# A change to a kernel

A Trainium2 kernel in raw Bass. Each change is traced through the code before it is run; then its result is given, and at the end why.

## The inputs

From the reference program:

~~~python
D_MODEL = 2048
BATCH = 1
SEQ = 256
DEPTH = 2
MIX_WIDTH = D_MODEL
SWA_WIDTH = MIX_WIDTH // 2
DN_WIDTH = MIX_WIDTH - SWA_WIDTH
HEAD_DIM = 64
N_Q_HEADS = SWA_WIDTH // HEAD_DIM
KV_GROUP = 8
N_KV_HEADS = N_Q_HEADS // KV_GROUP
WINDOW = 128
BLOCK = 128
ROPE_THETA = 10000.0
DN_HEAD_DIM = 128
DN_HEADS = DN_WIDTH // DN_HEAD_DIM
CONV_WIDTH = 4
CHUNK = 64
N_EXPERTS = 16
N_GROUPS = 4
EXPERTS_PER_GROUP = N_EXPERTS // N_GROUPS
TOP_K = 2
D_EXPERT = D_MODEL // 4
ALPHA = (2 * DEPTH) ** 0.25
BETA_INIT = (8 * DEPTH) ** -0.25
LN_EPS = 1e-5
RMS_EPS = 1e-6
SWA_KV_DIM = N_KV_HEADS * HEAD_DIM
DN_QKV_DIM = 3 * DN_WIDTH
PROJ_SIZES = (SWA_WIDTH, SWA_KV_DIM, SWA_KV_DIM, DN_QKV_DIM, DN_WIDTH, DN_HEADS, DN_HEADS)
PROJ_DIM = sum(PROJ_SIZES)
kernel_name = "hymba_swa_sink_gdn_grouped_moe_deepnorm"
_drawn_inputs = setup_inputs
def setup_inputs(seed: int = 0) -> dict:
    key = jax.random.key(seed)
    ks = jax.random.split(key, 20)
    f32 = jnp.float32
    def nrm(k, shape, scale):
        return jax.random.normal(k, shape, f32) * scale
    x = nrm(ks[0], (BATCH, SEQ, D_MODEL), 1.0)
    positions = jnp.broadcast_to(jnp.arange(SEQ, dtype=jnp.int32), (BATCH, SEQ))
    w_in = nrm(ks[1], (DEPTH, D_MODEL, PROJ_DIM), D_MODEL ** -0.5)
    attn_sinks = nrm(ks[2], (DEPTH, N_Q_HEADS), 0.5)
    conv_w = nrm(ks[3], (DEPTH, CONV_WIDTH, DN_QKV_DIM), CONV_WIDTH ** -0.5)
    a_log = jnp.log(jax.random.uniform(ks[4], (DEPTH, DN_HEADS), f32, 1.0, 16.0))
    dt = jnp.exp(jax.random.uniform(ks[5], (DEPTH, DN_HEADS), f32, math.log(1e-3), math.log(1e-1)))
    dt_bias = dt + jnp.log(-jnp.expm1(-dt))
    dn_norm_w = 1.0 + nrm(ks[6], (DEPTH, DN_HEAD_DIM), 0.02)
    w_out = nrm(ks[7], (DEPTH, MIX_WIDTH, D_MODEL), MIX_WIDTH ** -0.5 * BETA_INIT)
    ln1_g = 1.0 + nrm(ks[8], (DEPTH, D_MODEL), 0.02)
    ln1_b = nrm(ks[9], (DEPTH, D_MODEL), 0.02)
    router_w = nrm(ks[10], (D_MODEL, N_EXPERTS), D_MODEL ** -0.5)
    router_bias = nrm(ks[11], (N_EXPERTS,), 0.01)
    w_gate = nrm(ks[12], (DEPTH, N_EXPERTS, D_MODEL, D_EXPERT), D_MODEL ** -0.5)
    w_up = nrm(ks[13], (DEPTH, N_EXPERTS, D_MODEL, D_EXPERT), D_MODEL ** -0.5)
    w_down = nrm(ks[14], (DEPTH, N_EXPERTS, D_EXPERT, D_MODEL), D_EXPERT ** -0.5 * BETA_INIT)
    ln2_g = 1.0 + nrm(ks[15], (DEPTH, D_MODEL), 0.02)
    ln2_b = nrm(ks[16], (DEPTH, D_MODEL), 0.02)
    return {"x": x, "positions": positions, "w_in": w_in, "attn_sinks": attn_sinks,
            "conv_w": conv_w, "a_log": a_log, "dt_bias": dt_bias, "dn_norm_w": dn_norm_w,
            "w_out": w_out, "ln1_g": ln1_g, "ln1_b": ln1_b, "router_w": router_w,
            "router_bias": router_bias, "w_gate": w_gate, "w_up": w_up, "w_down": w_down,
            "ln2_g": ln2_g, "ln2_b": ln2_b}
def setup_inputs(seed=0):
    import zlib
    import numpy as np
    out = dict(_drawn_inputs(seed))
    spreads = {}
    factors = {'attn_sinks': 4.108, 'dn_norm_w': 3.969}
    for name, (base, spread) in spreads.items():
        noise = np.random.default_rng([zlib.crc32(name.encode()), seed]).standard_normal(out[name].shape)
        drawn = base * np.exp(spread * noise) if base else spread * noise
        out[name] = jnp.asarray(drawn.astype(out[name].dtype))
    for name, factor in factors.items():
        out[name] = (out[name] * factor).astype(out[name].dtype)
    return out
~~~

## The kernel

This version passes the check below. Parts that the changes do not touch are left out, as marked.

~~~python
from contextlib import ExitStack
import numpy as np
import concourse.bass as bass
from concourse import mybir
F32 = mybir.dt.float32
F32R = mybir.dt.float32r
I32 = mybir.dt.int32
ACT = mybir.ActivationFunctionType
ALU = mybir.AluOpType
AX = mybir.AxisListType
P = 128
WINDOW = 128
# ... lines 13 to 22 left out
        self.sem, self.per = sem, per
# ... lines 24 to 44 left out
def trunk(nc, x_in, positions, w_in, attn_sinks, conv_w, a_log, dt_bias, dn_norm_w, w_out, ln1_g, ln1_b,
          router_w, router_bias, w_gate, w_up, w_down, ln2_g, ln2_b, out):
    depth, D, proj_dim = w_in.shape
    T = x_in.shape[1]
    NT = T // P
    KC = D // P
# ... lines 51 to 66 left out
    PANEL = 512
# ... lines 68 to 78 left out
    N_OUT = D // PANEL
# ... lines 80 to 93 left out
    DVE_FINAL = [(0, 0, 512), (0, 512, 1024), (1, 0, 512), (1, 512, 1024), (1, 1024, 1536), (1, 1536, 1792)]
# ... lines 95 to 104 left out
    LEAD = EXP_SLOTS + EXTRA_SLOTS
    LEAD_SLOTS = list(range(1, 8)) + list(range(9, LEAD)) + [0, 8]
    BIG_HOMES, BIG_PIECES = EXP_SLOTS // 2, PAIR_PIECES // 2
    LEAD_PAIRS = 4
    LEAD_PIECES = LEAD_PAIRS * PAIR_PIECES
    FIRST_ONCE = (12, 13, 14, 15, 7)
    LEAD_HOME = {g: LEAD + i for i, g in enumerate(FIRST_ONCE)}
    LEAD_HOME.update(zip([g for g in range(LEAD + FIRST) if g not in FIRST_ONCE], LEAD_SLOTS))
    lead_last = {home: g for g, home in LEAD_HOME.items()}
    for g in range(LEAD + FIRST, LEAD_PIECES):
        late = g >= LEAD_PIECES - EXP_SLOTS
        usable = [home for home in range(LEAD + FIRST) if 3 * late <= home < LEAD or (LEAD <= home < LEAD + 2 and g < PAIR_PIECES + 16 and lead_last[home] < PAIR_PIECES)]
        LEAD_HOME[g] = min(usable, key=lambda home: lead_last[home])
        lead_last[LEAD_HOME[g]] = g
    LEAD_USES = [sum(home == s for home in LEAD_HOME.values()) for s in range(LEAD + FIRST)]
    assert all(uses <= 2 * LEAD_PAIRS for uses in LEAD_USES)
    PAIR_COUNTED = PAIR_PIECES - 2
    assert MIX_PIECES % RING == 0 and PAIR_PIECES == 2 * EXP_SLOTS
    MIX_USES = MIX_PIECES // RING
    GATHER_TURNS = ((0, 1), (2,), (3,), ())
    LEVELS = P.bit_length() - 1
    N_FLAGS = 3 * n_exp
    AB_AT, TAPS_AT, COLS_AT = T, T + 64, T + 64 + 12 * n_dn
    assert COLS_AT + 2 * depth * KC <= PANEL
    ctx = ExitStack()
    with ctx:
        def sb(name, shape, dt=F32):
            return ctx.enter_context(nc.sbuf_tensor(name, shape, dt))
        def signal(name, per):
            return Signal(ctx.enter_context(nc.semaphore(name)), per)
        ring = sb("ring", [P, RING + 2, PIECE])
        x_nat = sb("x_nat", [P, NT, D])
        x_t = sb("x_t", [P, KC * T])
        xT = x_t[:, :].rearrange("p (c t) -> p c t", c=KC)
        spare = ring[:, RING:RING + 2, :].rearrange("p r n -> p (r n)")
        def combined(m, which):
            at = (m % 2) * 6 * HW + which * 2 * HW
            return spare[:, at:at + 2 * HW].rearrange("p (a n) -> p a n", a=2)
        mix_acc = sb("mix_acc", [P, KC * T])
        mixT = mix_acc[:, :].rearrange("p (c t) -> p c t", c=KC)
        acc = mix_acc[:, :].rearrange("p (t d) -> p t d", t=NT)
        region_a = sb("region_a", [P, 7168])
        region_a_at = nc.sbuf_base - 4 * 7168
        probs = region_a[:, 0:6144].rearrange("p (h k) -> p h k", h=n_q)
        def dn_mat(i):
            return region_a[:, i * 1024:(i + 1) * 1024].rearrange("p (t h c) -> p t h c", t=NT, h=HALF)
        decay, l_t, a_t = (dn_mat(i) for i in range(3))
        inv_t = dn_mat(4)
        BLK = P // 2
        blocks = [slice(0, BLK), slice(BLK, P)]
        def dn_blocks(at):
            return region_a[:, at:at + 512].rearrange("p (t h c) -> p t h c", t=NT, h=HALF)
        inv_c, invt_c, masked = dn_blocks(3072), dn_blocks(3584), dn_blocks(5120)
        act_n = region_a[:, 0:PANEL]
        hid_n = region_a[:, PANEL:2 * PANEL]
        hid_t = region_a[:, 2 * PANEL:3 * PANEL].rearrange("p (f s) -> p f s", f=FC)
        y_hi = nc.alloc_sbuf_tensor_at("y_hi", [P, D], F32R, offset=region_a_at + 4 * 1792)
        y_lo = nc.alloc_sbuf_tensor_at("y_lo", [P, D], F32R, offset=region_a_at + 4 * (1792 + D))
# ... lines 163 to 168 stand in the diff
        kv_w = region_b[:, PIECE:PIECE + KC * 2 * kv_dim].rearrange("p (k n) -> p k n", k=KC)
        assert PIECE + KC * 2 * kv_dim <= 6144
        qkv_t = region_b[:, :].rearrange("p (f w h t) -> p f w h t", f=2, w=3, h=HALF)
        region_cd = sb("region_cd", [P, 2 * NT * q_dim])
        def sums_at(ap):
            return ap.rearrange("p (c t) -> p c t", t=P)
        x_sums = [sums_at(mix_acc[:, KC // 2 * T:KC // 2 * T + 1024]), sums_at(mix_acc[:, KC // 2 * T + 1024:]),
                  sums_at(region_a[:, 6144:7168]), sums_at(spare[:, 12 * HW:12 * HW + 1024])]
        mix_sums = [sums_at(x_t[:, n * 1024:(n + 1) * 1024]) for n in range(4)]
        first_product = sb("first_product", [P, HW])
        def corner(src, row, col, lo, hi):
            v = src[:, 2 * lo:2 * hi, row * P:(row + 1) * P].rearrange("p (c e) t -> p c e t", e=2)
            return v[:, :, col, :]
        region_c = region_cd[:, 0:NT * q_dim]
        q_rot = region_c[:, :].rearrange("p (t n) -> p t n", t=NT)
        z_act = q_rot
        region_d = region_cd[:, NT * q_dim:]
        q_t = region_d[:, :].rearrange("p (c t) -> p c t", t=T)
        o_nat = region_d[:, :].rearrange("p (t n) -> p t n", t=NT)
        ln_par = region_cd[:, 0:2 * D].rearrange("p (g d) -> p g d", g=2)
        slot_gate = sb("slot_gate", [P, 1])
        ln_tmp = region_a[:, 0:D]
        ln1_par = region_a[:, D:3 * D].rearrange("p (g d) -> p g d", g=2)
        turn_gate = sb("turn_gate", [P, 2 * P + 4])
        gate_col = turn_gate[:, P:P + 4].rearrange("p (t e) -> p t e", t=NT)
        rot_slot = sb("rot_slot", [P, PIECE])
        k_rot = rot_slot[:, 2 * PANEL:3 * PANEL].rearrange("p (t v u d) -> p t v u d", t=NT, v=n_kv, u=2)
        v_nat = sb("v_nat", [P, NT, n_kv * HEAD_DIM])
        k_t = rot_slot[:, 3 * PANEL:].rearrange("p (v t) -> p v t", v=n_kv)
        v_rot = rot_slot[:, 0:2 * PANEL]
        rot_a = v_rot[:, 0:PANEL]
        rot_b = v_rot[:, PANEL:2 * PANEL]
        conv_y = conv_sq[:, 0:2 * PANEL].rearrange("p (a c) -> p a c", a=2)
        square = conv_sq[:, 2 * PANEL:].rearrange("p (a c) -> p a c", a=2)
        prob_t = sb("prob_t", [P, 4, 3 * P])
        prob_flat = prob_t[:, :, :].rearrange("p a c -> p (a c)")
        xg_half = [region_a[:, 6144:7168], prob_flat[:, 0:1024]]
        w_ab = prob_flat[:, 0:KC * 32].rearrange("p (k n) -> p k n", k=KC)
        ab_part = prob_flat[:, KC * 32:KC * 32 + T]
        logit_part = prob_flat[:, 0:2 * P].rearrange("p (t s) -> p t s", t=NT)
        pick2 = prob_flat[:, 1024:1024 + 2 * P].rearrange("p (t s) -> p t s", t=NT)
        v_beta = v_rot[:, :].rearrange("p (t h c) -> p t h c", t=NT, h=HALF)
        k_in = conv_y[:, 0, :].rearrange("p (h c) -> p h c", h=HALF)
        k_out = conv_y[:, 1, :].rearrange("p (h c) -> p h c", h=HALF)
        squares = [square[:, 0, :], square[:, 1, :], rot_a, rot_b]
        norm_rows = square[:, 0, :]
        v_new = square[:, :, :].rearrange("p t (h c) -> p t h c", h=HALF)
        def w_t(h):
            return prob_t[:, h // 2, (h % 2) * P:(h % 2 + 1) * P]
        def state(h):
            return prob_t[:, 2 + h // 2, (h % 2) * P:(h % 2 + 1) * P]
        ident = sb("ident", [P, P])
        tri = sb("tri", [P, P])
        tri_strict = sb("tri_strict", [P, P])
        ones = sb("ones", [P, P])
        level_mask = sb("level_mask", [P, LEVELS - 1, BLK])
        pair_mask = sb("pair_mask", [P, BLK])
        ident_c = sb("ident_c", [P, BLK])
        level_full = region_a[:, 0:LEVELS * P].rearrange("p (v c) -> p v c", v=LEVELS)
        pair_full = region_a[:, LEVELS * P:(LEVELS + 1) * P]
        win_mask = sb("win_mask", [P, 3 * P])
        slot_id = sb("slot_id", [P, P])
        before = sb("before", [P, EPG, EPG])
# ... lines 232 to 267 left out
        stats = sb("stats", [P, NT, D // PANEL, 6])
# ... lines 269 to 287 left out
        bank = [ctx.enter_context(nc.psum_tensor(f"bank{i}", [P, PANEL], F32)) for i in range(8)]
# ... lines 289 to 406 left out
        scat_put = signal("scat_put", 8)
# ... lines 408 to 414 left out
        hi_ready = signal("hi_ready", 4)
        y_ready = signal("y_ready", 4)
# ... lines 417 to 439 left out
        lead_slot += [region_a[:, n * PIECE:(n + 1) * PIECE] for n in (1, 2, 0)]
# ... lines 441 to 447 left out
        def _(pool):
# ... lines 449 to 462 left out
            pool.sem_inc(consts.sem, 1)
# ... lines 464 to 545 left out
            for i, (t, lo, hi) in enumerate(POOL_FINAL):
                part = x_nat[:, t, lo:hi]
                g, b = (ln_par[:, w, lo:hi] for w in range(2))
# ... lines 549 to 553 left out
        def _(sp):
# ... lines 555 to 559 left out
            for t in range(NT):
                for h in range(2):
                    cols = slice(h * D // 2, (h + 1) * D // 2)
                    sp.dma_start(x_nat[:, t, cols], x_in[0, t * P:(t + 1) * P, cols]).then_inc(x_loaded[t][h].sem, 16)
# ... lines 564 to 638 left out
            for l in range(depth):
# ... lines 640 to 648 left out
                for n, (i, j) in enumerate(ORDER):
# ... lines 650 to 657 left out
                    if (i, j) == (1, 3):
                        sp.wait_ge(layer_open.sem, layer_open.at(l, 4))
                        sp.sem_inc(open_seen.sem, 1)
# ... lines 661 to 694 left out
                sp.sem_inc(route_seen.sem, 1)
# ... lines 696 to 707 left out
            def store(t, lo, hi):
                sp.dma_start(out[0, t * P:(t + 1) * P, lo:hi], x_nat[:, t, lo:hi]).then_inc(stored.sem, 16)
# ... lines 710 to 720 left out
        def _(pe):
            pe.wait_ge(consts.sem, 1)
            def transposes(g, src, dst):
                for j in range(4):
                    last = pe.transpose(dst[:, j * P:(j + 1) * P], src(j), ident[:, :])
                return last
# ... lines 727 to 732 left out
            for l in range(depth):
# ... lines 734 to 847 left out
                def fast_panel(i, lo=0, hi=28):
# ... lines 849 to 853 left out
                    for j, name in units[lo:hi]:
# ... lines 855 to 1026 left out
                for half in range(2):
# ... lines 1028 to 1076 left out
                    for lev in range(LEVELS - 1):
                        if lev:
                            pe.wait_ge(inv_ready.sem, inv_ready.at(l, n_inv + lev))
                        pe.sem_inc(blocks_seen.sem, 1)
# ... lines 1081 to 1085 left out
                        if lev:
                            pe.wait_ge(masked_ready.sem, masked_ready.at(l, n_tlt + lev))
                            pe.sem_inc(blocks_seen.sem, 1)
# ... lines 1089 to 1097 left out
                    pe.sem_inc(blocks_seen.sem, 1)
# ... lines 1099 to 1105 left out
                    pe.sem_inc(blocks_seen.sem, 1)
# ... lines 1107 to 1159 left out
                    pe.wait_ge(rout_loaded.sem, 32)
                for g in range(4):
                    pe.wait_ge(xt_act.sem, xt_act.at(l, 4 + g + 1))
                    m = router(0, g)
                m.then_inc(part_done.sem, 1)
                spin(5, 3)
                for g in range(4, 7):
                    pe.wait_ge(ln_done.sem, ln_done.at(l, g + 1))
                    if g == 6:
                        pe.wait_ge(xt_act.sem, xt_act.at(l, 5))
                    turn_x(g, 1, bank[XT_BANKS[1][g]])
                pe.wait_ge(part_read.sem, part_read.at(l, 1))
                pe.wait_ge(xt_act.sem, xt_act.at(l, 9))
                router(1, 0)
                pe.wait_ge(ln_done.sem, ln_done.at(l, 8))
                turn_x(7, 1, bank[XT_BANKS[1][7]])
                for g in (1, 2):
                    pe.wait_ge(xt_act.sem, xt_act.at(l, 9 + g))
                    router(1, g)
                pe.wait_ge(xt_dve.sem, xt_dve.at(l, 5))
                router(1, 3).then_inc(part_done.sem, 1)
                for t in range(NT):
                    pe.wait_ge(part_read.sem, part_read.at(l, t + 1))
                    m = pe.matmul(bank[5][:, 64 + t * n_exp:64 + (t + 1) * n_exp], logit_part[:, t, :],
                                  sum_groups[:, :], start=True, stop=True)
                m.then_inc(logit_done.sem, 1)
                spin(6, 13)
                pe.wait_ge(member_ready.sem, member_ready.at(l, 1))
                member = r[:, 4]
                pe.matmul(bank[5][:, 0:n_exp], tri_strict[:, :], member[:, 0, :], start=True, stop=True)
                pe.matmul(bank[5][:, n_exp:2 * n_exp], tri_strict[:, :], member[:, 1, :], start=True, stop=False)
                pe.matmul(bank[5][:, n_exp:2 * n_exp], ones[:, :], member[:, 0, :], start=False, stop=True)
                pe.matmul(bank[5][:, 2 * n_exp:3 * n_exp], ones[:, :], member[:, 0, :], start=True, stop=False)
                pe.matmul(bank[5][:, 2 * n_exp:3 * n_exp], ones[:, :], member[:, 1, :], start=False, stop=True)\
                    .then_inc(rank_done.sem, 1)
                def gather(q, b):
                    if b == 3:
                        pe.wait_ge(gather_read.sem, gather_read.at(q, 1))
                    for j in range(4):
                        for t in range(NT):
                            c = 4 * b + j
                            m = pe.matmul(bank[GATHER_BANKS[b]][:, j * P:(j + 1) * P],
                                          x_nat[:, t, c * P:(c + 1) * P], pick2[:, t, :],
                                          start=(t == 0), stop=(t == NT - 1))
                    m.then_inc(gather_done.sem, 1)
                def scatter(i, pieces=range(8)):
                    for n in pieces:
                        t, c = n // 4, n % 4
                        if n >= 6:
                            pe.wait_ge(scat_added.sem, scat_added.at(i + l, 1 if n == 6 else 5))
                        pe.matmul(bank[SCATTER_BANKS[n]][:, :], scat[:, t, :], y_hi[:, c * PANEL:(c + 1) * PANEL],
                                  start=True, stop=False)
                        pe.matmul(bank[SCATTER_BANKS[n]][:, :], scat[:, t, :], y_lo[:, c * PANEL:(c + 1) * PANEL],
                                  start=False, stop=True).then_inc(scat_put.sem, 1)
                spin(6, 4)
                def residual(t, c):
                    return pe.matmul(bank[4 * t + c][:, :], ident[:, :], acc[:, t, c * PANEL:(c + 1) * PANEL],
                                     start=True, stop=False)
# ... lines 1218 to 1228 stand in the diff
                            .then_inc(scat_put.sem, 1)
                def down_by_column(q, here, weights):
                    for m, c in enumerate(DOWN_ORDER):
                        n = 16 + 2 * m
                        if m == 1:
                            pe.wait_ge(scat_ready.sem, q + (l + 2))
                            pe.wait_ge(scat_added.sem, scat_added.at(q + l, 8))
                            residual(0, DOWN_ORDER[3]).then_inc(ring_free.sem, 2)
                        here(n)
                        here(n + 1)
                        pe.wait_ge(scat_added.sem, scat_added.at(q + l, c + 1 if c else 7))
                        for f in range(FC):
                            if m == 3 and f == 2:
                                column_out(q, 2)
                            for e in range(2):
                                rows = slice(e * SLOTS, (e + 1) * SLOTS)
                                mm = pe.matmul(bank[4 + c][rows, :], hid_t[:, f, rows],
                                               weights(n + e)[:, f * PANEL:(f + 1) * PANEL],
                                               start=(f == 0), stop=(f == FC - 1))
                        mm.then_inc(down_done.sem, 1)
                        if m in (1, 2):
                            column_out(q, m - 1)
                    column_out(q, 3)
                def pair_turn(q, turn=4, last=False):
                    first = turn == 0
                    uses = q * 2 if turn == LEAD_PAIRS else pairs0 * 2
                    if l or turn == 4:
                        uses = pe.snap(uses)
                    def weights(n):
                        if turn < LEAD_PAIRS:
                            return lead_home(turn * PAIR_PIECES + n)[0]
                        if last:
                            return exp_slot[n % EXP_SLOTS]
                        return big_home[(n // 4 * 2 + n % 2) % BIG_HOMES][:, n // 2 % 2 * PIECE:(n // 2 % 2 + 1) * PIECE]
                    def here(n):
                        if turn == 4 and not last:
                            if n // 2 % 2 == 0:
                                m = n // 4 * 2 + n % 2
                                pe.wait_ge(landed[2 * (m % BIG_HOMES)].sem, (uses + (m // BIG_HOMES + 1)) * 16)
                            return
                        if turn == LEAD_PAIRS:
                            home = n % EXP_SLOTS
                            use = n // EXP_SLOTS + 1
                        else:
                            g = turn * PAIR_PIECES + n
                            home, use = LEAD_HOME[g], len(lead_before(g)) + 1
                        if home < EXP_SLOTS and home % 2 == 0:
                            pe.wait_ge(landed[home].sem, (uses + use) * 16)
                        else:
                            pe.wait_ge(lead_landed[home].sem, lead_landed[home].at(l, use + 2 * LEAD_PAIRS * (turn == LEAD_PAIRS)) * 16)
                    if not first:
                        pe.wait_ge(scat_ready.sem, q + (l + 1))
                        pe.wait_ge(scat_added.sem, scat_added.at(q + (l - 1), 8))
                    pe.wait_ge(pick2_ready.sem, q + (l + 1))
                    for w in range(2):
                        for j in range(4):
                            n = 8 * w + 2 * j
                            if w == 0:
# ... lines 1287 to 1310 left out
                    if first:
                        m.then_inc(scat_put.sem, 8)
                    pe.wait_ge(y_ready.sem, (q + (l + 1)) * 4)
# ... lines 1314 to 1324 left out
                    if last:
# ... lines 1326 to 1343 left out
                    if turn == LEAD_PAIRS - 1:
                        pe.wait_ge(scat_added.sem, scat_added.at(q + l, 8))
                        for home in range(EXP_SLOTS):
                            pe.sem_inc(landed[home].sem, 16 * (2 * LEAD_PAIRS - LEAD_USES[home]))
# ... lines 1348 to 1357 left out
                pair_turn(last_pair, last=True)
        @block.scalar
        def _(act):
            act.wait_ge(consts.sem, 1)
            def take_x(layer, t, groups=(0, 1)):
                for g in [4 * t + i for i in groups]:
                    act.wait_ge(xt_done.sem, xt_done.at(layer, g + 1))
                    src = bank[XT_BANKS[0][g]]
                    if layer == 0:
                        m = act.activation(xT[:, g % 4 * 4:g % 4 * 4 + 4, t * P:(t + 1) * P],
                                           src[:, :].rearrange("p (c t) -> p c t", c=4), ACT.Copy)
# ... lines 1369 to 1375 left out
            for t in range(NT):
                act.wait_ge(x_loaded[t][0].sem, 16)
                act.sem_inc(layer_open.sem, 2)
                take_x(0, t)
            for l in range(depth):
                s = Steps(act, act_steps, l)
                def read_x(g, rnd, src):
                    t, c = g // 4, 4 * (g % 4)
                    act.wait_ge(xt_done.sem, xt_done.at(l, 8 * rnd + g + 1))
                    act.activation(xT[:, c:c + 4, t * P:(t + 1) * P],
                                   src[:, :].rearrange("p (c t) -> p c t", c=4), ACT.Copy).then_inc(xt_act.sem, 1)
# ... lines 1387 to 1390 left out
                def copy_first(f):
# ... lines 1392 to 1394 left out
                    act.activation(first_product[:, :], bank[FAST_BANKS[FAST[f]][0]][:, 0:HW], ACT.Copy)\
                        .then_inc(fast_copied.sem, 1)
                def read_q(g):
                    act.wait_ge(tq_done.sem, tq_done.at(l, g + 2))
                    act.activation(q_t[:, g // 2 * 4:g // 2 * 4 + 4, g % 2 * P:(g % 2 + 1) * P],
                                   bank[(6, 7, 5, 6)[g]][:, :].rearrange("p (c t) -> p c t", c=4), ACT.Copy)\
                        .then_inc(tq_read.sem, 1)
                act.wait_ge(tq_done.sem, tq_done.at(l, 1))
                act.activation(k_t[:, :, :].rearrange("p v t -> p (v t)"), bank[5][:, :], ACT.Copy)\
# ... lines 1404 to 1407 left out
                act.activation(ab_part, bank[4][:, 0:T], ACT.Copy).then_inc(ab_part_read.sem, 1)
# ... lines 1409 to 1446 left out
                for h in range(n_q):
# ... lines 1448 to 1450 left out
                    act.activation(prob_t[:, h % 4, :], bank[4 + h % 2][:, 0:3 * P], ACT.Copy)\
# ... lines 1452 to 1460 left out
                act.activation(gate_rows_t[:, :], bank[7][:, 0:P], ACT.Copy).then_inc(rows_read.sem, 1)
# ... lines 1462 to 1480 left out
                for half in range(2):
# ... lines 1482 to 1487 left out
                        silu_z0()
                        silu_z1()
                    act.wait_ge(u0_done.sem, u0_done.at(l, half + 1))
                    s.do(act.activation(prob_t[:, 0:2, 0:2 * P], bank[7][:, :].rearrange("p (a c) -> p a c", a=2), ACT.Copy))
                    act.activation(v_new[:, 0].rearrange("p h c -> p (h c)"), bank[4][:, :], ACT.Copy)\
                        .then_inc(v0_ready.sem, 1)
                    act.wait_ge(s_done.sem, s_done.at(l, half + 1))
                    s.do(act.activation(o_nat[:, 0, half * PANEL:(half + 1) * PANEL], bank[5][:, :], ACT.Copy))
                    act.activation(prob_t[:, 2:4, 0:2 * P], bank[6][:, :].rearrange("p (a c) -> p a c", a=2), ACT.Copy)\
                        .then_inc(s_ready.sem, 1)
                    rms_root(half, 0)
                    act.wait_ge(v1_done.sem, v1_done.at(l, half + 1))
                    act.activation(v_new[:, 1].rearrange("p h c -> p (h c)"), bank[4][:, :], ACT.Copy)\
                        .then_inc(v1_ready.sem, 1)
                    rms_root(half, 1)
                    for t in range(NT):
                        act.wait_ge(to_done.sem, to_done.at(l, 2 * half + t + 1))
                        c = q_dim // P + half * HALF
                        act.activation(mixT[:, c:c + HALF, t * P:(t + 1) * P],
                                       bank[4 + t][:, :].rearrange("p (c t) -> p c t", c=4), ACT.Copy)\
                            .then_inc(to_read.sem, 1)
                copy_first(3)
                for t in range(NT):
                    act.wait_ge(var_ready.sem, var_ready.at(l, t + 1))
                    act.activation(ln_s[:, 0, t:t + 1], mean_var[:, t, 1:2], ACT.Sqrt, bias=eps_dn[:, 2:3])\
                        .then_inc(ln_sqrt.sem, 1)
                for g in range(7):
                    read_x(g, 1, bank[XT_BANKS[1][g]])
                    if g in (3, 6):
                        if g == 6:
                            act.activation(exp_zero[:, :], zero[:, :], ACT.Exp)
                        act.wait_ge(part_done.sem, part_done.at(l, g // 4 + 1))
                        act.activation(logit_part[:, g // 4, :], bank[4][:, g // 4 * P:(g // 4 + 1) * P], ACT.Copy)\
                            .then_inc(part_read.sem, 1)
                act.wait_ge(logit_done.sem, logit_done.at(l, 1))
                act.activation(r[:, 0].rearrange("p t e -> p (t e)"), bank[5][:, 64:64 + NT * n_exp],
                               ACT.Exp, scale=-1.0)\
                    .then_inc(logit_exp.sem, 1)
                act.sem_inc(scat_ready.sem, 1)
                act.sem_inc(y_ready.sem, 4)
                pairs0 = pairs1 if l else 0
                def gather_out(n):
                    for b in range(4):
                        act.wait_ge(gather_done.sem, gather_done.at(n, b + 1))
                        act.activation(xg_half[b // 2][:, b % 2 * PANEL:(b % 2 + 1) * PANEL],
                                       bank[GATHER_BANKS[b]][:, :], ACT.Copy).then_inc(gather_read.sem, 1)
                gather_out(pairs0)
                act.wait_ge(moe_open.sem, l + 1)
                pairs1 = act.value_load(pairs[0:1, bass.ds(l + 1, 1)], min_val=n_exp // 2, max_val=depth * TURNS // 2)
                def pair_turn(q, last, first=False):
                    if first:
                        act.wait_ge(route_ready.sem, l + 1)
                    act.wait_ge(gateup_done.sem, q * 2 + 1)
                    act.activation(act_n, bank[2][:, :], ACT.Silu).then_inc(silu_ready.sem, 1)
                    act.wait_ge(hidt_done.sem, q + 1)
                    act.activation(hid_t[:, :, :].rearrange("p f s -> p (f s)"), bank[2][:, :], ACT.Copy)\
                        .then_inc(hidt_read.sem, 1)
                    act.wait_ge(scat_put.sem, scat_put.at(q + l, 8))
                    for e in range(2):
                        rows = slice(e * SLOTS, (e + 1) * SLOTS)
                        act.activation(slot_gate[rows, :], bank[0][rows, P + e:P + e + 1], ACT.Copy)
                    turned = bank[0][:, 0:2 * (P + 2)].rearrange("p (t c) -> p t c", t=NT)[:, :, 0:P]
                    act.activation(scat, turned, ACT.Copy).then_inc(scat_ready.sem, 1)
# ... lines 1551 to 1557 stand in the diff
                last_pair = act.value_load(last_pairs[0:1, bass.ds(l, 1)], min_val=n_exp // 2 - 1,
                                           max_val=depth * TURNS // 2)
                pair_turn(pairs0, False, first=True)
                with act.Fori(pairs0 + 1, last_pair) as q:
                    pair_turn(act.snap(q * 1), False)
                pair_turn(last_pair, True)
                def root_of(t):
                    act.wait_ge(var_ready.sem, var_ready.at(l, 2 + t + 1))
                    act.activation(ln_s[:, 0, t:t + 1], mean_var[:, t, 1:2], ACT.Sqrt, bias=eps_dn[:, 2:3])\
                        .then_inc(ln_sqrt.sem, 1)
                def normalise(t, lo, hi):
                    c = lo // PANEL
                    return act.activation(x_nat[:, t, lo:hi], bank[4 * t + c][:, lo % PANEL:(hi - 1) % PANEL + 1], ACT.Identity,
                                          scale=ln_s[:, 1, t:t + 1], bias=ln_s[:, 2, t:t + 1])
                for t in range(NT):
                    if t == 0 or l == depth - 1:
                        root_of(t)
                    act.wait_ge(shift_ready.sem, shift_ready.at(l, t + 1))
                    if l == depth - 1:
                        for tile, lo, hi in POOL_FINAL:
                            if tile == t:
                                normalise(t, lo, hi).then_inc(final_norm.sem, 1)
                        continue
                    for c in range(2):
                        normalise(t, c * PANEL, (c + 1) * PANEL).then_inc(layer_open.sem, 1)
                    take_x(l + 1, t, (0,))
                    if t == 0:
                        root_of(1)
                    take_x(l + 1, t, (1,))
                s.close()
        @block.vector
        def _(dve):
            tt, ts, stt = dve.tensor_tensor, dve.tensor_scalar, dve.scalar_tensor_tensor
            dve.sem_inc(ring_free.sem, EXP_SLOTS)
            dve.wait_ge(consts.sem, 1)
            def take_x(layer, g):
                t, c0 = g // 4, 4 * (g % 4)
                dve.wait_ge(xt_done.sem, xt_done.at(layer, g + 1))
                src = bank[XT_BANKS[0][g]]
                if layer == 0:
                    m = dve.tensor_copy(xT[:, c0:c0 + 4, t * P:(t + 1) * P], src[:, :].rearrange("p (c t) -> p c t", c=4))
                else:
                    for j in range(4):
                        c = c0 + j
                        m = ts(xT[:, c, t * P:(t + 1) * P], src[:, j * P:(j + 1) * P],
                               ln2_cols[:, 0, layer - 1, c:c + 1], ln2_cols[:, 1, layer - 1, c:c + 1],
                               ALU.mult, ALU.add)
                m.then_inc(xt_dve.sem, 1)
            for t in range(NT):
                dve.wait_ge(x_loaded[t][1].sem, 16)
                dve.sem_inc(layer_open_dve.sem, 2)
                for g in (4 * t + 2, 4 * t + 3):
                    take_x(0, g)
            for l in range(depth):
                s = Steps(dve, dve_steps, l)
                def read_x(g, rnd, src):
                    t, c = g // 4, 4 * (g % 4)
                    dve.wait_ge(xt_done.sem, xt_done.at(l, 8 * rnd + g + 1))
                    dve.tensor_copy(xT[:, c:c + 4, t * P:(t + 1) * P],
                                    src[:, :].rearrange("p (c t) -> p c t", c=4)).then_inc(xt_dve.sem, 1)
                def add_sums(src, sums, lo, hi):
                    a11, a12, a21, a22 = (corner(src, row, col, lo, hi) for row in range(2) for col in range(2))
                    s1, s2, s3, s4 = (v[:, lo:hi, :] for v in sums)
# ... lines 1621 to 1676 left out
                if l == 0:
# ... lines 1678 to 1694 left out
                    dve.sem_inc(rope_dve.sem, 1)
# ... lines 1696 to 1709 left out
                dve.sem_inc(proj_read.sem, 1)
                dve.sem_inc(roped.sem, 1)
# ... lines 1712 to 1723 left out
                for i in range(2):
# ... lines 1725 to 1732 left out
                    dve.sem_inc(roped.sem, 1)
# ... lines 1734 to 1769 left out
                def conv(p):
                    half, w = p // 3, p % 3
                    i = 3 + p
                    for b in range(2):
# ... lines 1774 to 1794 left out
                        dve.sem_inc(conv_ready.sem, 1)
                    dve.sem_inc(proj_read.sem, 1)
# ... lines 1797 to 1950 left out
                def add_panel(i, t):
                    if N_IN + i in FAST:
                        mixed = region_a[:, t * PANEL:(t + 1) * PANEL]
# ... lines 1954 to 1964 left out
                def layer_norm(t):
# ... lines 1966 to 1971 left out
                    for g in range(4):
                        cols = slice(g * D // 4, (g + 1) * D // 4)
                        part = slice(g * KC // 4, (g + 1) * KC // 4)
                        stt(out=x_nat[:, t, cols].rearrange("p (c q) -> p q c", q=P),
# ... lines 1976 to 1983 left out
                for i in range(N_OUT - 2):
# ... lines 1985 to 1987 left out
                    dve.sem_inc(proj_read.sem, 1)
# ... lines 1989 to 1991 left out
                collect(3, region_a, 0, PANEL)
# ... lines 1993 to 2002 left out
                dve.sem_inc(proj_read.sem, 1)
# ... lines 2004 to 2062 left out
                s.link(ts(pair_n[:, :], n_pairs_f, float(n_exp // 2 - 1), None, ALU.add))
                s.link(ts(ext[:, 2, 0:1], n_pairs_f, pairs_f[:, 0:1], float(n_exp // 2), ALU.add, ALU.add))
                s.do(dve.tensor_copy(pairs_f[:, 0:1], ext[:, 2, 0:1]))
                s.do(ts(last_pairs[:, bass.ds(l, 1)], ext[:, 2, 0:1], -1.0, None, ALU.add))
                s.link(dve.tensor_copy(pairs[:, bass.ds(l + 1, 1)], ext[:, 2, 0:1]))
                dve.sem_inc(moe_open.sem, 1)
                s.link(tt(hot[:, :, :], bc(cum[:, side, :], 1, EXTRA), bc(extra_id[:, :], 2, N_FLAGS), ALU.is_equal))
                s.link(tt(hot[:, :, :], hot[:, :, :], bc(flags[:, :], 1, EXTRA), ALU.mult))
                s.link(tt(hot_w[:, :, :], hot[:, :, :], bc(flag_exp[:, :], 1, EXTRA), ALU.mult))
                s.link(dve.tensor_reduce(ext[:, 0, :], hot_w[:, :, :], AX.X, ALU.add))
                s.link(tt(hot_w[:, :, :], hot[:, :, :], bc(flag_off[:, :], 1, EXTRA), ALU.mult))
                s.link(dve.tensor_reduce(ext[:, 1, :], hot_w[:, :, :], AX.X, ALU.add))
                s.do(dve.tensor_copy(extra_e[:, 2:], ext[:, 0, :]))
                s.link(dve.tensor_reduce(hot_e[:, :, :], hot.rearrange("p j (a e) -> p j e a", a=3), AX.X, ALU.add))
                for t in range(NT):
                    h1 = hot_w[:, :, 0:n_exp]
                    s.link(tt(h1, hot_e[:, :, :], bc(slot1[:, t, :], 1, EXTRA), ALU.mult))
                    s.link(dve.tensor_reduce(slot_of[:, t, n_exp:TURNS], h1, AX.X, ALU.add))
                    s.link(tt(h1, hot_e[:, :, :], bc(gate[:, t, :], 1, EXTRA), ALU.mult))
                    s.link(dve.tensor_reduce(gate_of[:, t, n_exp:TURNS], h1, AX.X, ALU.add))
                    s.link(tt(slot_of[:, t, n_exp:TURNS], slot_of[:, t, n_exp:TURNS], ext[:, 1, :], ALU.subtract))
                    s.link(ts(slot_of[:, t, n_exp:TURNS], slot_of[:, t, n_exp:TURNS], -1.0, None, ALU.add))
                dve.sem_inc(route_ready.sem, 1)
                pairs0 = pairs1 if l else 0
                pairs1 = dve.value_load(pairs[0:1, bass.ds(l + 1, 1)], min_val=n_exp // 2, max_val=depth * TURNS // 2)
                last_of = dve.value_load(pair_n[0:1, 0:1], min_val=n_exp // 2 - 1, max_val=TURNS // 2 - 1)
                def add_scattered(i, begin=False):
                    for n in range(8):
                        t, c = n // 4, n % 4
                        dve.wait_ge(scat_put.sem, scat_put.at(i + l, n + 1))
                        a = acc[:, t, c * PANEL:(c + 1) * PANEL]
                        got = bank[SCATTER_BANKS[n]][:, :]
                        if begin:
                            q0 = c * PANEL // KC
                            x = x_nat[:, t, :].rearrange("p (c q) -> p q c", c=KC)[:, q0:q0 + PANEL // KC, :]
                            m = stt(out=a.rearrange("p (q c) -> p q c", c=KC), in0=x, scalar=ALPHA,
                                    in1=got.rearrange("p (q c) -> p q c", c=KC), op0=ALU.mult, op1=ALU.add)
                        else:
                            m = tt(a, got, a, ALU.add)
                        m.then_inc(scat_added.sem, 1)
                def column_stats(m, tiles=(0, 1)):
                    for t in tiles:
                        c = DOWN_ORDER[m]
                        dve.wait_ge(scat_put.sem, scat_put.at(pairs1 + l, 2 * m + t + 1))
                        if m < 3:
                            s.link(tt(bank[4 * t + c][:, :], bank[4 * t + c][:, :], acc[:, t, c * PANEL:(c + 1) * PANEL], ALU.add))
                        s.do(dve.bn_stats(stats[:, t, c, :], bank[4 * t + c][:, :]))
                def pair_turn(pair, q, first=False, second=False, last=False):
                    dve.wait_ge(gateup_done.sem, q * 2 + 2)
                    dve.wait_ge(silu_ready.sem, q + 1)
                    tt(hid_n.rearrange("p (f q) -> p q f", f=FC), bank[3][:, :].rearrange("p (q f) -> p q f", f=FC),
                       act_n.rearrange("p (q f) -> p q f", f=FC), ALU.mult).then_inc(hid_ready.sem, 1)
                    if first:
                        dve.wait_ge(scat_put.sem, scat_put.at(q + l, 8))
                        dve.sem_inc(scat_added.sem, 8)
                    else:
                        add_scattered(q, begin=second)
                    pick_pair(pair * 2 + 2).then_inc(pick2_ready.sem, 1)
# ... lines 2121 to 2126 stand in the diff
                            op0=ALU.mult, op1=ALU.subtract).then_inc(y_ready.sem, 1)
                        if last and n in (1, 2):
                            column_stats(n - 1)
                pair_turn(0, pairs0, first=True)
                pair_turn(1, dve.snap(pairs0 + 1) if l else 1, second=True)
                with dve.Fori(2, last_of) as pair:
                    pair_turn(pair, dve.snap(pairs0 + pair))
                pair_turn(last_of, dve.snap(pairs0 + last_of), last=True)
                dve.wait_ge(cols_read.sem, 1)
                def shift(t):
                    dve.wait_ge(ln_sqrt.sem, ln_sqrt.at(l, 2 + t + 1))
                    s.link(dve.reciprocal(ln_s[:, 1, t:t + 1], ln_s[:, 0, t:t + 1]))
                    ts(ln_s[:, 2, t:t + 1], mean_var[:, t, 0:1], ln_s[:, 1, t:t + 1], -1.0, ALU.mult, ALU.mult)\
                        .then_inc(shift_ready.sem, 1)
                def final_part(i):
                    t, lo, hi = DVE_FINAL[i]
                    c = lo // PANEL
                    return t, slice(lo, hi), bank[4 * t + c][:, lo % PANEL:(hi - 1) % PANEL + 1]
                def scaled(i):
                    t, cols, v = final_part(i)
                    if cols.start % PANEL + cols.stop % PANEL:
                        dve.wait_ge(final_norm.sem, len(POOL_FINAL))
                    stt(out=v, in0=v, scalar=mean_var[:, t, 0:1], in1=ln_par[:, 0, cols], op0=ALU.subtract, op1=ALU.mult)\
                        .then_inc(final_steps.sem, 1)
                def shifted(i):
                    t, cols, v = final_part(i)
                    dve.wait_ge(final_steps.sem, i + 1)
                    stt(out=x_nat[:, t, cols], in0=v, scalar=ln_s[:, 1, t:t + 1],
                        in1=ln_par[:, 1, cols], op0=ALU.mult, op1=ALU.add).then_inc(final_ready.sem, 1)
                column_stats(3, (0,))
                spread_of(2, 0)
                if l == depth - 1:
                    dve.wait_ge(affine_loaded.sem, affine_loaded.at(depth - 1, 32))
                    scaled(0)
                    shift(0)
                    column_stats(3, (1,))
                    spread_of(2, 1)
                    scaled(1)
                    shift(1)
                    s.sync()
                    for i in (0, 1):
                        shifted(i)
                    for i in range(2, len(DVE_FINAL)):
                        scaled(i)
                    for i in range(2, len(DVE_FINAL)):
                        shifted(i)
                    s.close()
                    continue
                def normal(t, c):
                    ts(x_nat[:, t, c * PANEL:(c + 1) * PANEL], bank[4 * t + c][:, :], mean_var[:, t, 0:1], ln_s[:, 1, t:t + 1],
                       ALU.subtract, ALU.mult).then_inc(layer_open_dve.sem, 1)
                shift(0)
                for c in (2, 3):
                    normal(0, c)
                column_stats(3, (1,))
                spread_of(2, 1)
                dve.sem_inc(scat_added.sem, 8)
                take_x(l + 1, 2)
# ... lines 2185 to 2209 left out
~~~

## The check

Each version is built for the chip and then run in the instruction-level simulator with its race detector on. The run must end, and the outputs must be finite and agree with the reference within bounds. A version can fail by a data race, a semaphore race, a deadlock, NaN or inf, wrong values, a read of memory that it has not written, or a refusal by the build. The simulator fills memory that was never written with NaN and refuses most reads of bytes that still belong to an earlier tile.

## Change 1, to the kernel above

~~~diff
--- before.py
+++ after.py
@@ -163,6 +163,8 @@
         scat_rows = nc.alloc_sbuf_tensor_at("scat_rows", [P, NT * P], F32R,
                                             offset=region_a_at + 4 * (1792 + 2 * D))
         scat = scat_rows[:, :].rearrange("p (t c) -> p t c", t=NT)
+        y_full = region_a[:, 1792:1792 + D]
+        scat_full = region_a[:, 1792 + 2 * D:1792 + 2 * D + NT * P].rearrange("p (t c) -> p t c", t=NT)
         assert 1792 + 2 * D + NT * P <= 6144
         region_bq = sb("region_b", [P, 4 * PIECE])
         region_b, conv_sq = region_bq[:, 0:3 * PIECE], region_bq[:, 3 * PIECE:]
@@ -1218,11 +1220,17 @@
                 def column_out(q, m):
                     c = DOWN_ORDER[m]
                     cols = slice(c * PANEL, (c + 1) * PANEL)
+                    if m == 3:
+                        pe.wait_ge(hi_ready.sem, q * 4 + 4)
+                        for t in range(NT):
+                            if t:
+                                residual(1, c)
+                            pe.matmul(bank[4 * t + c][:, :], scat_full[:, t, :], y_full[:, cols], start=False, stop=True)\
+                                .then_inc(scat_put.sem, 1)
+                        return
                     pe.wait_ge(y_ready.sem, (q + (l + 1)) * 4 + (m + 1))
                     for t in range(NT):
-                        if t and m == 3:
-                            residual(1, c)
-                        hi = pe.matmul(bank[4 * t + c][:, :], scat[:, t, :], y_hi[:, cols], start=m < 3, stop=False)
+                        hi = pe.matmul(bank[4 * t + c][:, :], scat[:, t, :], y_hi[:, cols], start=True, stop=False)
                         if t == 0 and m < 2:
                             hi.then_inc(ring_free.sem, 2)
                         pe.matmul(bank[4 * t + c][:, :], scat[:, t, :], y_lo[:, cols], start=False, stop=True)\
@@ -1551,7 +1559,8 @@
                     act.wait_ge(scat_ready.sem, q + (l + 2))
                     for n, c in enumerate(DOWN_ORDER):
                         act.wait_ge(down_done.sem, q * 4 + (n + 1))
-                        act.activation(y_hi[:, c * PANEL:(c + 1) * PANEL], bank[4 + c][:, :], ACT.Copy,
+                        y = y_full if last and n == 3 else y_hi
+                        act.activation(y[:, c * PANEL:(c + 1) * PANEL], bank[4 + c][:, :], ACT.Copy,
                                        scale=slot_gate[:, 0:1]).then_inc(hi_ready.sem, 1)
                     if not last:
                         gather_out(q + 1)
@@ -2121,6 +2130,8 @@
                     for n, c in enumerate(DOWN_ORDER):
                         if last and n == 3:
                             column_stats(2)
+                            dve.sem_inc(y_ready.sem, 1)
+                            break
                         dve.wait_ge(hi_ready.sem, q * 4 + (n + 1))
                         cols = slice(c * PANEL, (c + 1) * PANEL)
                         stt(out=y_lo[:, cols], in0=bank[4 + c][:, :], scalar=slot_gate[:, 0:1], in1=y_hi[:, cols],
~~~

### Trace

1. The hunks, in order.
   - Allocation: adds two fp32 views of `region_a`, `y_full` at words 1792..3839 and `scat_full` at words 5888..6143, shaped [P, 2, 128].
   - PE `column_out`: for m == 3 it waits on `hi_ready` instead of `y_ready`. It does one fp32 matmul per tile with start=False into banks c and 4+c, with `residual(1, c)` before the second. For m < 3 the start flag becomes the constant True.
   - ACT `pair_turn`: in the last turn, n == 3 writes its column through `y_full`.
   - DVE `pair_turn`: in the last turn, n == 3 does `column_stats(2)`, a bare `y_ready` increment of 1, then `break`. Its `hi_ready` wait and its `y_lo` write go away.

2. Do the new views name the bytes of the old tensors? `region_a_at = nc.sbuf_base - 4 * 7168` follows directly on `region_a`, whose row is 28672 bytes. `y_hi` sits at +4*1792, and `y_full` starts at word 1792. `scat_rows` sits at +4*(1792 + 2*2048) = +4*5888, and `scat_full` starts at word 5888 and ends at 6144. Both rearrange to (t c) with t = 2. The views coincide, and nothing is allocated.

3. Who writes `scat_full` before the read? ACT writes `scat` from bank 0, then increments `scat_ready`. PE waits `scat_ready` at q + (l + 2) at m == 1, before any `column_out` call. The fp32 read takes the stored bits under another dtype. Both matmul operands are plain fp32, as are those of `residual` in the same bank, so no F32R operand is paired with an fp32 one.

4. Who writes `y_full` for column c = DOWN_ORDER[3]? ACT in the last turn, with `.then_inc(hi_ready.sem, 1)` on the activation. The count before pair q is 4q, and n = 0..3 bring it to 4q+4. PE waits `q * 4 + 4`. With q = 7 the wait is 32, and ACT's increments up to the end of pair 7 total 32. ACT alone is shown incrementing this semaphore, so the value means that the fourth activation has finished. The other three columns stay F32R and still feed the hi/lo pair.

5. Does another reader still expect `y_hi` or `y_lo` in column 3? The PE branch returns before both hi/lo matmuls, and DVE breaks before the `stt`. Earlier turns have last False on ACT and DVE and keep the split. The call of `down_by_column` is in omitted lines; its residual at m == 1 and old start=m<3 belong to the final column pass, whose partners are `column_stats`. No printed line calls it elsewhere.

6. Can `residual(1, c)` overwrite bank 4+c while something reads it? That bank holds the down product. Formerly ACT and DVE both read it, and `y_ready` +4 covered both. Now DVE's n == 3 read is gone, and ACT's read ends before `hi_ready` 4q+4. DVE may be inside `column_stats(2)` at that moment, which uses banks DOWN_ORDER[2] and 4+DOWN_ORDER[2]. Those are different banks, so no collision arises. The Trainium skill's PSUM page makes two engines at once on the same bank and 32-partition quadrant an error; these banks are disjoint.

7. Does the accumulation survive? For t = 0, `residual(0, DOWN_ORDER[3])` at m == 1 opens bank c with start=True. The products between go to other banks: 4+DOWN_ORDER[2], 4+c, and the banks of earlier columns. Then the full product has start=False, stop=True and adds. For t = 1, `residual(1, c)` opens bank 4+c over all 128 rows and the full product adds to it. The PSUM page says that first_mm clears only its own bank, so bank c keeps its bits. `acc` for that residual was finished before `scat_added.at(q + l, 8)`, waited at m == 1; DVE only reads `acc` in `column_stats`.

8. Does the `y_ready` count stay whole? DVE gives n = 0, 1, 2 by `stt` and n = 3 by `sem_inc`: four per pair. The next layer's first wait is (q + l' + 1)*4. For l' = 1, q = 8 it is 40, namely 8*4 from DVE and 2*4 from ACT. All increments are needed, so no early pass exists.

9. Can the bare increment meet the m == 2 wait for +3 in place of the third `stt`? A sequencer increment does not wait for earlier engine work. But `column_stats(2)` first waits `scat_put` at 5 and 6, and PE posts those inside `column_out(q, 2)`, after its own wait for `y_ready` +3. The bare increment therefore follows that wait, and the third `stt` has completed by then.

10. Is there a cycle? PE at m == 3 runs `column_out(q, 2)` at f == 2, needing `y_ready` +3. DVE gives this at n == 2 before it enters `column_stats(1)`. That call needs `scat_put` 3 and 4, posted by `column_out(q, 1)` after m == 2's down. Then PE posts `down_done` 4, ACT posts `hi_ready` 4, and PE goes on. DVE's `column_stats(2)` needs `scat_put` 6, already posted. The m == 3 branch posts 7 and 8 in tile order, which `column_stats(3, (0,))` and `(1,)` await.

11. What else did the removed waits cover? PE's `y_ready` +4 also showed DVE past column 2's waits. Later reuse of the banks and of `region_a` comes in the next layer. The printed route there is `scat_put` 7 for tile 0 and 8 for tile 1, then statistics, `shift`, and `layer_open` or `layer_open_dve`, with all of `column_stats(2)` ahead of it on DVE. DVE's lost `hi_ready` +4 wait is implied by `scat_put` 7, and its next wait, 4(q+1)+1, needs the missed increment too.

12. Values: the fourth column formerly used hi + lo, and now one fp32 product. The selection is the same matrix, and the gate is applied by the same `scale=slot_gate[:, 0:1]`. The result should be equal or nearer to the reference. A 512-column fp32 output fills exactly one bank.

13. Weighing: the riskiest new access is `residual(1, c)` over bank 4+c together with the read of `y_full`. Both are closed by `pe.wait_ge(hi_ready.sem, q * 4 + 4)`, with DVE's read of that bank removed. The bare `y_ready` increment is closed by the `scat_put` waits before it. A clean run is expected; what remains is the omitted call site and the next layer's opening waits.

Verdict before the run: it passes the check (chance of passing: 89 in 100).

### Result

The version read memory that it had not written, or went out of bounds.

~~~text
RuntimeError: Attempt to read data for sbuf tensor region_a (id: 10) accessed memory that's potentially conflicting with
  - scat_rows_51 (line 163, 
~~~

## Why change 1 failed

Another version passed the same check. Against the failing version:

~~~diff
--- before.py
+++ after.py
@@ -164,7 +164,7 @@
                                             offset=region_a_at + 4 * (1792 + 2 * D))
         scat = scat_rows[:, :].rearrange("p (t c) -> p t c", t=NT)
         y_full = region_a[:, 1792:1792 + D]
-        scat_full = region_a[:, 1792 + 2 * D:1792 + 2 * D + NT * P].rearrange("p (t c) -> p t c", t=NT)
+        scat_full = region_a[:, 6144:6144 + NT * P].rearrange("p (t c) -> p t c", t=NT)
         assert 1792 + 2 * D + NT * P <= 6144
         region_bq = sb("region_b", [P, 4 * PIECE])
         region_b, conv_sq = region_bq[:, 0:3 * PIECE], region_bq[:, 3 * PIECE:]
@@ -1555,6 +1555,8 @@
                         rows = slice(e * SLOTS, (e + 1) * SLOTS)
                         act.activation(slot_gate[rows, :], bank[0][rows, P + e:P + e + 1], ACT.Copy)
                     turned = bank[0][:, 0:2 * (P + 2)].rearrange("p (t c) -> p t c", t=NT)[:, :, 0:P]
+                    if last:
+                        act.activation(scat_full, turned, ACT.Copy)
                     act.activation(scat, turned, ACT.Copy).then_inc(scat_ready.sem, 1)
                     act.wait_ge(scat_ready.sem, q + (l + 2))
                     for n, c in enumerate(DOWN_ORDER):
~~~

The change adds `scat_full`, a view of `region_a` at words 1792 + 2*2048 = 5888 to 6143. The tensor `scat_rows` is placed separately over those same bytes. In the last turn ACT writes them only through `act.activation(scat, turned, ACT.Copy)`, so they belong to `scat_rows`. The message reports a read of `region_a` conflicting with `scat_rows_51`. The only printed read of those words by the `region_a` name after that write is PE's `scat_full[:, t, :]` at m == 3. The deciding rule comes from the message and the stated check: most reads through one tensor of bytes last written through another are refused, and this matmul's read is one of them.

`y_full` does not trip it, since ACT writes the column read, `DOWN_ORDER[3]`, under that name in the last turn.

The first hunk moves `scat_full` to words 6144 to 6399. The second hunk adds, under `if last:`, `act.activation(scat_full, turned, ACT.Copy)` ahead of the `scat_ready` increment, so the words read are written under their own name. This gives the read a writer the checker accepts.

The addresses coincide and the `scat_ready` wait orders write before read, so the checker's ownership rule is what objects. Whether a chip's fp32 matmul would want a full fp32 write there instead of an F32R one is not run.

The trace in hindsight. Step 3 went wrong: "The fp32 read takes the stored bits under another dtype." It answered who writes `scat_full` with a write to `scat`, which is the other tensor, and assumed that equal bytes and an ordered wait are enough. The stated check refuses most reads of bytes that belong to another tile, and step 2 had already shown two names on one address. The diff itself showed the contrast: for y it adds `y = y_full if last and n == 3 else y_hi`, a writer under the view's own name, while no line writes `scat_full`.

Step 5 speaks of an "old start=m<3" without noting that the constant True is equivalent, because m == 3 now returns earlier. Step 13 names the read of `y_full` and `residual(1, c)` as the riskiest accesses and passes over the `scat_full` read. The counts of `y_ready` (40) and `hi_ready` (32), the latter for q = 7, recount correctly.

To carry over. When a change adds a second name for bytes of a separately placed tensor, check for each new view that the last write before each read is under that same name; for most reads an ordered write through the other name does not satisfy this checker.
